# A change to a kernel

A Trainium2 kernel in raw Bass. Each change is traced through the code before it is run; then its result is given, and at the end why.

## The inputs

From the reference program:

~~~python
D_MODEL = 1024
BATCH = 1
SEQ = 1024
DEPTH = 1
DEC_BATCH = 8
DEC_SEQ = 4
PAST_LEN = 1024
PAGE_SIZE = 128
A_HEADS = 8
A_HEAD_DIM = 64
A_ROT_DIM = A_HEAD_DIM // 4
A_PATTERNS = ((128, 1), (512, 4), (2048, 16))
A_MAX_WINDOW = 2048
A_WIDTH = A_HEADS * A_HEAD_DIM
B_HEADS = 8
B_NOPE_DIM = 64
B_ROPE_DIM = 32
B_V_DIM = 64
B_Q_LORA = 384
B_KV_LORA = 256
D_FF = 4 * D_MODEL
PLE_DIM = 256
ROPE_THETA = 500000.0
RMS_EPS = 1e-6
Q_BLOCK = 128
IN_SPLITS = (A_WIDTH, A_WIDTH, A_WIDTH, B_Q_LORA, B_KV_LORA, B_ROPE_DIM, D_MODEL, D_MODEL)
D_IN = sum(IN_SPLITS)
kernel_name = 'hybrid_dilated_mla_decoder_step'
_drawn_inputs = setup_inputs
def setup_inputs(seed: int = 0) -> dict:
    key = jax.random.key(seed)
    ks = jax.random.split(key, 26)
    n_pages = PAST_LEN // PAGE_SIZE
    n_used = DEC_BATCH * n_pages
    n_phys = (5 * n_used + 3) // 4
    wb = min(A_MAX_WINDOW, PAST_LEN)
    f32 = jnp.float32
    def nrm(k, shape, scale=1.0):
        return jax.random.normal(k, shape, f32) * scale
    def gain(k, shape):
        return 1.0 + 0.05 * jax.random.normal(k, shape, f32)
    page_table = jax.random.permutation(ks[6], n_phys)[:n_used].reshape(DEC_BATCH, n_pages).astype(jnp.int32)
    return {
        'x_prompt': nrm(ks[0], (BATCH, SEQ, D_MODEL)),
        'x_sample': nrm(ks[1], (DEC_BATCH, DEC_SEQ, D_MODEL)),
        'cache_win_k': nrm(ks[2], (DEPTH, DEC_BATCH, wb, A_HEADS, A_HEAD_DIM)),
        'cache_win_v': nrm(ks[3], (DEPTH, DEC_BATCH, wb, A_HEADS, A_HEAD_DIM)),
        'cache_ckv': nrm(ks[4], (DEPTH, n_phys, PAGE_SIZE, B_KV_LORA)),
        'cache_kpe': nrm(ks[5], (DEPTH, n_phys, PAGE_SIZE, B_ROPE_DIM)),
        'page_table': page_table,
        'p_prompt': nrm(ks[7], (DEPTH, BATCH, SEQ, PLE_DIM)),
        'p_sample': nrm(ks[8], (DEPTH, DEC_BATCH, DEC_SEQ, PLE_DIM)),
        'g_mix': gain(ks[9], (DEPTH, D_MODEL)),
        'w_in': nrm(ks[10], (DEPTH, D_MODEL, D_IN), D_MODEL ** -0.5),
        'g_q': gain(ks[11], (DEPTH, B_Q_LORA)),
        'w_uq': nrm(ks[12], (DEPTH, B_Q_LORA, B_HEADS * (B_NOPE_DIM + B_ROPE_DIM)), B_Q_LORA ** -0.5),
        'g_kv': gain(ks[13], (DEPTH, B_KV_LORA)),
        'w_uk': nrm(ks[14], (DEPTH, B_KV_LORA, B_HEADS, B_NOPE_DIM), B_KV_LORA ** -0.5),
        'w_uv': nrm(ks[15], (DEPTH, B_KV_LORA, B_HEADS, B_V_DIM), B_KV_LORA ** -0.5),
        'w_oa': nrm(ks[16], (DEPTH, A_WIDTH, D_MODEL), A_WIDTH ** -0.5),
        'w_ob': nrm(ks[17], (DEPTH, B_HEADS * B_V_DIM, D_MODEL), (B_HEADS * B_V_DIM) ** -0.5),
        'w_o': nrm(ks[18], (DEPTH, D_MODEL, D_MODEL), D_MODEL ** -0.5),
        'g_ffn': gain(ks[19], (DEPTH, D_MODEL)),
        'w_up': nrm(ks[20], (DEPTH, D_MODEL, D_FF), D_MODEL ** -0.5),
        'w_down': nrm(ks[21], (DEPTH, D_FF, D_MODEL), D_FF ** -0.5),
        'g_ple': gain(ks[22], (DEPTH, D_MODEL)),
        'w_ple_gate': nrm(ks[23], (DEPTH, D_MODEL, D_MODEL), D_MODEL ** -0.5),
        'w_ple': nrm(ks[24], (DEPTH, PLE_DIM, D_MODEL), PLE_DIM ** -0.5),
        'g_final': gain(ks[25], (D_MODEL,)),
    }
def setup_inputs(seed=0):
    import zlib
    import numpy as np
    out = dict(_drawn_inputs(seed))
    spreads = {}
    factors = {'cache_kpe': 3.624, 'g_q': 8.0, 'g_ple': 22.136}
    for name, (base, spread) in spreads.items():
        noise = np.random.default_rng([zlib.crc32(name.encode()), seed]).standard_normal(out[name].shape)
        drawn = base * np.exp(spread * noise) if base else spread * noise
        out[name] = __import__('jax').numpy.asarray(drawn.astype(out[name].dtype))
    for name, factor in factors.items():
        out[name] = (out[name] * factor).astype(out[name].dtype)
    return out
~~~

## The kernel

This version passes the check below. Parts that the changes do not touch are left out, as marked.

~~~python
import itertools
from contextlib import ExitStack
import numpy as np
import concourse.bass as bass
from concourse import mybir
F32 = mybir.dt.float32
F32R = mybir.dt.float32r
I32 = mybir.dt.int32
ALU = mybir.AluOpType
ACT = mybir.ActivationFunctionType
P = 128
D = 1024
# ... lines 13 to 20 left out
KD = D // P
# ... lines 22 to 190 left out
    half = g.nhalf[:out.shape[0], :].to_broadcast(list(out.shape))
    pool.tensor_tensor(out, out, half, ALU.pow).then_inc(done, 1)
def project_natural(g):
# ... lines 194 to 248 left out
    def low_part(eng, b, ks):
        n = BLK_COLS[b][1]
        return eng.tensor_tensor(w_lo[:, b % 2, ks, :n], w_st[:, ks, :n], w_hi[:, b % 2, ks, :n].bitcast(F32), ALU.subtract)
    halves = (slice(0, KD // 2), slice(KD // 2, KD))
    parts_to = lambda b: b + 2
    with nc.Block() as block:
# ... lines 255 to 326 left out
        def _(pool):
            for n in range(2 * NT):
# ... lines 329 to 331 left out
                pool.tensor_tensor(g.h_lo[where], hg[:, n % 2, :, :ROWS[t]], g.h_hi[where].bitcast(F32),
                                   ALU.subtract).then_inc(lo_done, 1)
# ... lines 334 to 552 left out
def rotate(dve, x, half, cos, sin, ra, rb, heads, step, at, done, turn):
# ... lines 554 to 563 left out
    dve.tensor_tensor(x1, ra[:, 0], rb[:, 0], ALU.subtract).then_inc(step, 1)
# ... lines 565 to 585 left out
def in_pairs(eng, n, body, peel=True):
# ... lines 587 to 634 left out
    before = lambda n, odd: len(range(odd, n, 2))
# ... lines 636 to 894 left out
def project_latents(g):
# ... lines 896 to 916 left out
    with nc.Block() as block:
# ... lines 918 to 924 left out
        def _(pool):
            pool.memset(q_nat[:, :, :].rearrange("p b (a e) -> p b a e", e=QW)[:, :, :, BH:P], 0.0).then_inc(clear, 1)
            for t in range(NT):
# ... lines 928 to 931 left out
                pool.tensor_tensor(cq_lo[:, t % 2, :, :r], cq_x[:, t % 2, :, :r], cq_hi[:, t % 2, :, :r].bitcast(F32),
                                   ALU.subtract).then_inc(cq_lo_s, 1)
                if t < NT - 1:
                    toks = slice(t * P, t * P + r)
                    pool.wait_ge(ck_hi_s, t + 1)
                    pool.tensor_tensor(ckv_lo[:, :, toks], g.ckv_t[:, :, toks], ckv_hi[:, :, toks].bitcast(F32),
                                       ALU.subtract).then_inc(ck_lo_s, 1)
# ... lines 939 to 944 left out
                if t < NT - 1:
# ... lines 946 to 949 left out
                    pool.tensor_tensor(lo[part], w[part], hi[part].bitcast(F32), ALU.subtract).then_inc(w_lo_s, 1)
# ... lines 951 to 1114 left out
        def _(dve):
            def low_query_weights(k):
                dve.wait_ge(uq_hi_s, k + 1)
                dve.tensor_tensor(uq_lo[:, k, :], g.w_uq_sb[:, k, :], uq_hi[:, k, :].bitcast(F32), ALU.subtract).then_inc(uq_lo_s, 1)
# ... lines 1119 to 1137 left out
            def rotate_queries(t):
# ... lines 1139 to 1150 left out
                dve.tensor_tensor(x1, ra[:r, 0], rb[:r, 0], ALU.subtract).then_inc(l_step, 1)
# ... lines 1152 to 1185 left out
def attend_latent(g, ahead):
# ... lines 1187 to 1215 left out
    with nc.Block() as block:
# ... lines 1217 to 1269 left out
        def _(dve):
# ... lines 1271 to 1289 left out
            def take(s):
# ... lines 1291 to 1296 left out
                dve.tensor_tensor(g.o_lo[place], src, g.o_hi[place].bitcast(F32), ALU.subtract).then_inc(o_got, 1)
# ... lines 1298 to 1361 left out
def attend_window(g, window):
# ... lines 1363 to 1374 left out
    late_hi_s = sem("late_hi")
# ... lines 1376 to 1382 left out
    with nc.Block() as block:
# ... lines 1384 to 1470 left out
        def _(dve):
# ... lines 1472 to 1486 left out
            def take(n):
# ... lines 1488 to 1493 left out
                dve.tensor_tensor(place(g.o_lo), src, place(g.o_hi).bitcast(F32), ALU.subtract).then_inc(o_got, 1)
# ... lines 1495 to 1497 left out
            for s in range(N):
                if s == N // 2:
                    late = (slice(None), slice(0, H // 2), slice(SEQ, T))
                    dve.tensor_copy(g.o_hi[late], g.o_late[:, :, :]).then_inc(late_hi_s, 1)
                    dve.wait_ge(late_hi_s, 1)
                    dve.tensor_tensor(g.o_lo[late], g.o_late[:, :, :], g.o_hi[late].bitcast(F32), ALU.subtract)
# ... lines 1504 to 1531 left out
    x, half = divmod(m, 2)
# ... lines 1533 to 1585 left out
def attend_latent_sample(g, ahead, window):
# ... lines 1587 to 1626 left out
        x, half = divmod(job, 2)
# ... lines 1628 to 1636 left out
        half = (odd - probs_at[b]) % 2
# ... lines 1638 to 1642 left out
    with nc.Block() as block:
# ... lines 1644 to 1813 left out
        def _(dve):
# ... lines 1815 to 1819 left out
                                         in1=mask[:, :], scale=-1.0, scalar=-FLOOR, op0=ALU.add, op1=ALU.min,
                                         accum_out=top[:, b, 0:1]).then_inc(s_got, 1)
            def invert(b):
                dve.wait_ge(e_done, b + 1)
                dve.reciprocal(top[:, b, 3:4], top[:, b, 2:3]).then_inc(inv_done, 1)
            def take_new(b):
                dve.wait_ge(pt_full, b + 1)
                dve.tensor_copy(prob_t[:TDEC, NPAGE, :], g.bank[:TDEC, 2, P:2 * P]).then_inc(new_got, 1)
            def take_values(b):
                dve.wait_ge(o_full, b + 1)
                dve.wait_ge(inv_done, b + 1)
                if b >= 1:
                    dve.wait_ge(ot_full, b)
                dve.tensor_scalar(o_nat[:, :], g.bank[:, 7, :KL], top[:, b, 3:4], None, ALU.mult).then_inc(o_taken, 1)
            def take_result(b):
                dve.wait_ge(ot_full, b + 1)
                dve.tensor_copy(o_t[:, :, BATCH * b:BATCH * (b + 1), :].rearrange("p k s c -> p k (s c)"),
                                g.bank[:, 7, KL:].rearrange("p (k c) -> p k c", k=2)).then_inc(ot_got, 1)
            for s in batch(0):
                take_keys(dve.tensor_copy, dve, s, 1)
            dve.wait_ge(mask_in, 16 * BATCH)
            largest(0)
            take_keys(dve.tensor_copy, dve, 4, 1)
            take_keys(dve.tensor_copy, dve, 5, 1)
            invert(0)
            take_probs(dve.tensor_copy, dve, 0, 1)
            take_new(0)
            take_keys(dve.tensor_copy, dve, 6, 1)
            take_values(0)
            take_keys(dve.tensor_copy, dve, 7, 1)
            take_result(0)
            largest(1)
            for m in (1, 3):
                take_window(dve.tensor_copy, dve, m)
            invert(1)
            take_probs(dve.tensor_copy, dve, 1, 1)
            take_new(1)
            take_window(dve.tensor_copy, dve, 5)
            take_values(1)
            take_window(dve.tensor_copy, dve, 7)
            take_result(1)
            take_window(dve.tensor_copy, dve, 9)
            dve.wait_ge(uv_full, 1)
            for odd in range(2):
                lo = E * odd
                src = g.bank[lo:lo + E, odd, :P].rearrange("p (a c) -> p a c", a=4)
                place = (slice(lo, lo + E), slice(H // 2, H), slice(SEQ, T))
                dve.tensor_copy(g.o_hi[place], src).then_inc(o_hi_s, 1)
                dve.wait_ge(o_hi_s, odd + 1)
                dve.tensor_tensor(g.o_lo[place], src, g.o_hi[place].bitcast(F32), ALU.subtract)
            for m in (11, 13, 15):
                take_window(dve.tensor_copy, dve, m)
HALF = T // 2
CW = HALF // 2
NP = FF // (2 * P)
Q = 4 * P
PRODUCTS = ("p1", "p2", "p6", "p5", "p7", "p3", "p4")
DOWN = ("d0", "d1", "d2", "d3")
# ... lines 1878 to 1883 stand in the diff
TAKES = {True: ("c22+x", "c21+p3", "c22+p5", "c22f", "c21+p5", "c21f", "c12+x", "c12f", "c11+p2", "c11f"),
         False: ("c11+p2", "c11f", "c22+x", "c22f", "c21+z", "c21f", "c12f")}
SUMS = {True: ("t3", "t1", "t2", "t4"), False: ("t1", "t2", "t3", "t4")}
def program_of_products():
    order = [(0, name) for name in ("p1", "p7", "p6", "p3", "p5", "p4", "p2")]
    for i in range(1, LAST):
        order += [(i, name) for name in PRODUCTS[:2] + DOWN + PRODUCTS[2:]]
    order += [(LAST, name) for name in PRODUCTS[:2] + ("d0",) + PRODUCTS[2:]]
    return order + [(LAST, "d1"), (NP, "d0"), (LAST, "d2"), (NP, "d1"), (LAST, "d3"), (NP, "d2"), (NP, "d3")]
ORDER = program_of_products()
ENTRY = {key: n for n, key in enumerate(ORDER)}
ENDS = list(itertools.accumulate(6 if name in DOWN else 1 for _, name in ORDER))
DONE = dict(zip(ORDER, ENDS))
ENDS_OF_CHUNKS = 6 * sum(name in DOWN for _, name in ORDER)
CHUNK = dict(zip(ORDER, itertools.accumulate([0] + [6 if name in DOWN else 0 for _, name in ORDER[:-1]])))
def bank_of(i, name):
    if i == 0:
        return {"p1": 0, "p6": 0, "p4": 0, "p7": 2, "p3": 2, "p5": 4, "p2": 6}[name]
    x = 2 * (i % 2)
    return {"p1": x, "p6": x, "p7": x, "p4": x, "p2": 2 - x, "p5": 4, "p3": 4}[name]
def loads_of(n):
    if n >= 4:
        quad = "w21" if n == 4 else "w22"
        return [(i, quad) for i in range(NP)] + [(NP, "d2" if n == 4 else "d3")]
    j = n % 2
    own, downs = ("w11", "w12")[j], ("d0", "d2") if j == 0 else ("d1", "d3")
    keys = []
    for i in range(NP + 1):
        if i == NP:
            keys += [(NP, ("d0", "d1")[j])] if n >= 2 else []
        elif i % 2 == n // 2:
            keys.append((i, own))
        elif i:
            keys += [(i, name) for name in downs]
    return keys
QUAD = {key: (n, at) for n in range(6) for at, key in enumerate(loads_of(n))}
def takes_until(i, label):
    return sum(len(TAKES[j == 0]) for j in range(i)) + TAKES[i == 0].index(label) + 1
def copies_until(i, name):
    return sum(len(COPIES[j == 0]) for j in range(i)) + COPIES[i == 0].index(name) + 1
def quads_until(i, name):
    return 4 * i + QUADS[i == 0].index(name) + 1
def sums_until(i, name):
    return 4 * i + SUMS[i == 0].index(name) + 1
class Step:
    def __init__(self, g, kind, w, act, out=None, gain=None, per_unit=3):
        self.kind, self.w, self.act, self.out, self.gain, self.per_unit = kind, w, act, out, gain, per_unit
        self.prev = g.steps[-1] if g.steps else None
        self.unit, self.chunk, self.turn, self.part, self.square = g.units, g.chunks, g.turns, g.parts, 2 * NCH * KD
        g.steps.append(self)
        g.units += KD
        g.chunks += per_unit * KD
        g.turns += KD // 2 * (2 if kind == "merge" else 1)
        g.parts += NCH * KD if out else 0
def run_tail(g):
    nc = g.nc
    room = Room(nc, RM)
# ... lines 1941 to 1947 left out
    g.k_hi, g.k_lo, g.k_sum = [], [], []
# ... lines 1949 to 1974 left out
    g.wp_hi = room("w_ple_hi", [P, 2, D], F32R)
    g.wp = Room(nc, room.next)("w_ple_sb", [P, 2, D])
    g.wp_lo = room("w_ple_lo", [P, 2, D], F32R)
# ... lines 1978 to 1985 left out
    (g.hg_s, g.hi_s, g.lo_s, g.sq_s, g.acc_s, g.clear_s, g.x_in, g.sum_s, g.stat_s, g.mean_s, g.root_s,
     g.diag_s, g.bc_s, g.bc_got, g.p_in, g.wp_in, g.p_hi_s, g.p_lo_s, g.wp_lo_s, g.sig_s, g.px_s, g.pdone_s, g.y_full) = map(g.sem, (
         "t_hg", "t_hi", "t_lo", "t_sq", "t_acc", "t_clear", "t_x_in", "t_sum", "t_stat", "t_mean", "t_root",
         "t_diag", "t_bc", "t_bc_got", "t_p_in", "t_wp_in", "t_p_hi", "t_p_lo", "t_wp_lo", "t_sig", "t_px", "t_pdone", "t_y_full"))
    (g.k_sum_s, g.k_hi_s, g.k_lo_pool, g.k_lo_dve, g.late_hi_s, g.late_lo_dve, g.late_lo_pool) = map(g.sem, (
# ... lines 1991 to 2005 left out
    with nc.Block() as block:
        @block.sync
        def _(sp):
# ... lines 2009 to 2023 left out
            sp.wait_ge(g.m_done, DONE[LAST, "p4"])
            sp.dma_start(g.wp[:, :, :], g.w_ple[0].rearrange("(k p) c -> p k c", p=P)).then_inc(g.wp_in, 16)
# ... lines 2026 to 2116 left out
            dve.memset(g.stat[:, :], float(D)).then_inc(g.stat_s, 1)
            copy_sums(dve, g, 3)
            take_y(g, dve, 1)
        @block.scalar
        def _(act):
            for q in range(2):
                load_gates(act, g, 0, q)
            def merge_pair(i, last=False):
                for q in range(6):
                    act.wait_ge(g.hg_s, i * 6 + merge.part + q + 1)
                    act.activation(chunk_of(z[0], i, q), g.hg[:, q % 2:q % 2 + 1, :], ACT.Copy).then_inc(g.hi_s, 1)
                    if last and q == 2:
                        high_of_weights(act, g, 0)
                    if not (last and q >= 4):
                        load_gates(act, g, i + (q + 2) // 6, (q + 2) % 6, i * 6 + q + 1)
            merge_pair(0)
            with act.Fori(1, KD // 2 - 1) as i:
                merge_pair(i)
            merge_pair(KD // 2 - 1, last=True)
            high_of_weights(act, g, 1)
            for m in range(KD):
                high_of_unit(act, g, m)
            round_mlp(act, g)
            def ple_pair(i):
                def sigmoid(q):
                    act.wait_ge(g.free, i * 12 + ple.chunk + 2 * q + 1)
                    act.activation(g.sig[:, q % 2, :], g.ple_tmp[:, q % 2, :], ACT.Sigmoid).then_inc(g.sig_s, 1)
                def square(q):
                    act.wait_ge(g.px_s, i * 6 + q + 1)
                    act.wait_ge(g.acc_s, i * 6 + 2 * NCH * KD + q)
                    act.activation(g.sq[:, :].unsqueeze(1), chunk_of(g.x, i, q), ACT.Square).then_inc(g.sq_s, 1)
                if first(i):
                    for q in range(3):
                        sigmoid(q)
                    for q in range(3):
                        square(q)
                for q in range(3 if first(i) else 0, 6):
                    sigmoid(q)
                    square(q)
            in_pairs(act, KD, ple_pair)
            take_y(g, act, 0)
def take_output_unit(dve, g, m):
    st = g.out_step
    for c in range(NCH):
        n = NCH * m + c
        x = g.x[:, m:m + 1, c * CH:(c + 1) * CH]
        bank = (NCH * (m % 2) + c) % 6
        dve.wait_ge(g.full, st.chunk + n + 1)
        dve.tensor_tensor(x, g.bank[:, bank:bank + 1, :CH], x, ALU.add).then_inc(g.free, 1)
        if m < KD - 1 or c < NCH - 1:
            add_square(dve, g, g.rstd_bc, c, n + 1)
        if m == KD - 1 and c == 1:
            sum_weights(dve, g, 0, "t3")
            sum_weights(dve, g, 0, "t1")
    dve.wait_ge(g.free, st.chunk + NCH * (m + 1))
    k = m % 4
    near, far = g.x[:, k, :HALF], g.x[:, k, HALF:]
# ... lines 2174 to 2191 stand in the diff
        act.wait_ge(g.full, g.out_step.chunk + NCH * KD)
    act.wait_ge(g.k_sum_s, 3 * k + 5)
    act.activation(g.k_hi[4][:, k, :], g.c[C_NAMES[k]][:, :], ACT.Copy).then_inc(g.late_hi_s, 1)
def late_part(g, n, half):
    ks, cols = slice(2 * half, 2 * half + 2), {5: slice(0, HALF), 6: slice(HALF, T)}[n]
    return g.x[:, 4 + 2 * half:6 + 2 * half, cols], g.k_hi[n][:, ks, :], g.k_lo[n][:, ks, :]
def high_late(act, g, n, half):
    src, hi, _ = late_part(g, n, half)
# ... lines 2200 to 2206 stand in the diff
    act.wait_ge(g.w_loaded[j], (m // 2 + st.turn + 1) * 16)
    act.wait_ge(g.full, st.chunk - 6 if m == 0 else st.chunk + NCH * (m - 1))
    act.activation(g.out_w[0][:, j], g.w_stage[:, j], ACT.Copy).then_inc(g.out_hi, 1)
def low_of_weights(pool, g, j, m):
    pool.wait_ge(g.full, g.out_step.chunk - 6 if m == 0 else g.out_step.chunk + NCH * (m - 1))
    pool.wait_ge(g.out_hi, m + 1)
    pool.tensor_tensor(g.out_w[1][:, j], g.w_stage[:, j], g.out_w[0][:, j].bitcast(F32), ALU.subtract).then_inc(g.w_split, 1)
def square_of_chunk(act, g, m, c):
    n = NCH * m + c
    act.wait_ge(g.free, g.out_step.chunk + n + 1)
    if n:
        act.wait_ge(g.acc_s, n)
    act.activation(g.sq[:, :].unsqueeze(1), g.x[:, m:m + 1, c * CH:(c + 1) * CH], ACT.Square).then_inc(g.sq_s, 1)
def high_of_unit(act, g, m):
    for c in range(NCH):
        if m == KD - 1 and c == 0:
            gain_first(act, g, 0, "w11")
            high_entry(act, g, 0, "p1")
            gain_first(act, g, 0, "w12")
        if m == KD - 1 and c == 1:
            gain_first(act, g, 0, "w21")
            gain_first(act, g, 0, "w22")
        if m == KD - 1 and c == 2:
            high_entry(act, g, 0, "p7")
        square_of_chunk(act, g, m, c)
    if m + 2 < KD:
        high_of_weights(act, g, m + 2)
    k = m % 4
    if m < 4:
        act.activation(g.k_hi[0][:, k, :], g.x[:, m, :HALF], ACT.Copy).then_inc(g.k_hi_s, 1)
        act.wait_ge(g.k_sum_s, m + 1)
        act.activation(g.k_hi[1][:, k, :], g.k_sum[1][:, k, :], ACT.Copy).then_inc(g.k_hi_s, 1)
    elif m < KD - 1:
        for n in (2, 3):
            high_of_sum(act, g, m, n)
def high_of_sum(act, g, m, n):
    act.wait_ge(g.k_sum_s, 3 * m - 8 + n)
    act.activation(g.k_hi[n][:, m % 4, :], g.k_sum[n][:, m % 4, :], ACT.Copy).then_inc(g.k_hi_s, 1)
def low_of_unit(pool, g, m):
    k = m % 4
    for n in range(2):
        pool.wait_ge(g.k_hi_s, 2 * m + n + 1)
        which = ((0, 1) if m < 4 else (2, 3))[n]
        if which == 2:
            pool.wait_ge(g.k_sum_s, 3 * m - 5)
        src = g.x[:, m, :HALF] if which == 0 else g.k_sum[which][:, k, :]
        pool.tensor_tensor(g.k_lo[which][:, k, :], src, g.k_hi[which][:, k, :].bitcast(F32), ALU.subtract).then_inc(g.k_lo_pool, 1)
def low_of_last(dve, g, n):
    dve.wait_ge(g.k_hi_s, 2 * KD - 3 + n)
    dve.tensor_tensor(g.k_lo[n][:, 3, :], g.k_sum[n][:, 3, :], g.k_hi[n][:, 3, :].bitcast(F32), ALU.subtract).then_inc(g.k_lo_dve, 1)
def wait_slot(eng, g, i, name):
    n = ENTRY[i, name]
    if n >= 3:
        eng.wait_ge(g.m_done, ENDS[n - 3])
    else:
        eng.wait_ge(g.full, g.out_step.chunk + NCH * (KD if n else KD - 1))
def slot_of(i, name):
# ... lines 2264 to 2274 left out
def load_mlp(sp, g):
# ... lines 2276 to 2284 left out
    for i in range(NP):
        if i == 0:
# ... lines 2287 to 2292 left out
            after(i, "p5")
            load_quad(sp, g, 1, "w21")
            after(i, "p4")
# ... lines 2296 to 2310 left out
        if 0 < i < LAST:
            after(i, "p5")
# ... lines 2313 to 2317 left out
            after(i, "p4")
            load_down(sp, g, i + 1, "d1")
    after(LAST, "p5")
# ... lines 2321 to 2325 left out
    after(LAST, "p4")
# ... lines 2327 to 2334 left out
def wait_gained(eng, g, i, name):
    if (i, name) in FIRST_GAINS:
        eng.wait_ge(g.gained_first, FIRST_GAINS.index((i, name)) + 1)
    else:
        eng.wait_ge(g.gained, GAINS.index((i, name)) + 1)
# ... lines 2340 to 2351 left out
    wait_raw(pool, g, i, name)
    pool.tensor_tensor(raw, raw, g.gains[:, 1, k:k + 4].unsqueeze(2).to_broadcast([P, 4, P]), ALU.mult).then_inc(g.gained, 1)
def quad_of(g, i, name):
    return g.raw[QUAD[i, name][0]][:, :]
def sum_weights(dve, g, i, name):
    product = g.e_sum[slot_of(i, "p6")][:, :]
    if name == "t1":
        wait_gained(dve, g, i, "w11")
        wait_gained(dve, g, i, "w21")
        if i == 0:
            dve.wait_ge(g.summed, sums_until(0, "t3"))
        out, one, other = quad_of(g, i, "w21"), quad_of(g, i, "w21"), quad_of(g, i, "w11")
    elif name == "t2":
        wait_gained(dve, g, i, "w22")
        dve.wait_ge(g.summed, sums_until(i, "t1"))
        wait_slot(dve, g, i, "p6")
        out, one, other = product, quad_of(g, i, "w22"), quad_of(g, i, "w21")
    elif name == "t3" and i == 0:
        wait_gained(dve, g, i, "w21")
        wait_gained(dve, g, i, "w22")
        dve.wait_ge(g.w_split, g.out_step.unit + KD)
        out, one, other = g.raw[2][:, :], quad_of(g, i, "w22"), quad_of(g, i, "w21")
    elif name == "t3":
        dve.wait_ge(g.summed, sums_until(i, "t2"))
        dve.wait_ge(g.e_ready, ENTRY[i, "p1"] + 1)
        out, one, other = quad_of(g, i, "w11"), product, quad_of(g, i, "w11")
    else:
        wait_gained(dve, g, i, "w12")
        dve.wait_ge(g.summed, sums_until(i, "t2"))
        if i:
            dve.wait_ge(g.e_ready, ENTRY[i, "p2"] + 1)
        out, one, other = g.raw[3][:, :] if i == 0 else quad_of(g, i, "w12"), quad_of(g, i, "w12"), product
    dve.tensor_tensor(out, one, other, ALU.subtract).then_inc(g.summed, 1)
def source_of(g, i, name):
    if name in DOWN:
        return quad_of(g, i, name)
    if name == "p6":
        return g.e_sum[slot_of(i, name)][:, :]
    if i == 0 and name in ("p7", "p4"):
        return g.raw[{"p7": 2, "p4": 3}[name]][:, :]
    return quad_of(g, i, {"p1": "w11", "p2": "w12", "p5": "w21", "p7": "w11", "p3": "w22", "p4": "w12"}[name])
def high_entry(act, g, i, name):
    if name in DOWN:
        wait_raw(act, g, i, name)
    elif name in ("p1", "p2", "p3"):
        wait_gained(act, g, i, {"p1": "w11", "p2": "w12", "p3": "w22"}[name])
    else:
        act.wait_ge(g.summed, sums_until(i, {"p5": "t1", "p6": "t2", "p7": "t3", "p4": "t4"}[name]))
    if name != "p6":
        wait_slot(act, g, i, name)
    act.activation(g.e_hi[slot_of(i, name)][:, :], source_of(g, i, name), ACT.Copy).then_inc(g.e_hi_s, 1)
def low_entry(pool, g, i, name):
    s = slot_of(i, name)
    pool.wait_ge(g.e_hi_s, ENTRY[i, name] + 1)
    if name == "p6":
        pool.wait_ge(g.summed, sums_until(i, "t4"))
    pool.tensor_tensor(g.e_lo[s][:, :], source_of(g, i, name), g.e_hi[s][:, :].bitcast(F32), ALU.subtract).then_inc(g.e_ready, 1)
# ... lines 2409 to 2419 stand in the diff
            scale_quad(pool, g, i, "w21")
        low_entry(pool, g, i, "p2")
        if i == LAST:
            scale_quad(pool, g, i, "w22")
        low_entry(pool, g, i, "d0")
        if i < LAST:
            scale_quad(pool, g, i, "w21")
            scale_quad(pool, g, i, "w22")
        if i < LAST:
            for name in DOWN[1:]:
                low_entry(pool, g, i, name)
            scale_quad(pool, g, i + 1, "w11")
        low_entry(pool, g, i, "p6")
        if i < LAST:
            scale_quad(pool, g, i + 1, "w12")
        for name in PRODUCTS[3:]:
            low_entry(pool, g, i, name)
def split_last(pool, g, stage, split, at):
    low_entry(pool, g, LAST, "d1")
    pool.wait_ge(g.taken, takes_until(LAST, "c12f"))
# ... lines 2440 to 2445 stand in the diff
            low_entry(pool, g, LAST, "d3")
            low_entry(pool, g, NP, "d2")
        if m == 4:
            low_entry(pool, g, NP, "d3")
            low_of_gate(pool, g, 0)
        low_of_unit_input(pool, g, m, g.h3_lo_s)
def split_ple(pool, g, stage, split, j, n):
    one = g.ones[:, 0:1].unsqueeze(2).to_broadcast([P, KD, P])
    pool.tensor_tensor(stage[:, j], stage[:, j], g.gains[:, 2, :].unsqueeze(2).to_broadcast([P, KD, P]), ALU.mult).then_inc(g.ple_gained, 1)
    pool.wait_ge(g.ple_gained, n - g.steps[-1].unit)
    pool.tensor_tensor(split[:, j, 0], stage[:, j], one, ALU.mult).then_inc(g.w_hi, 1)
    pool.wait_ge(g.w_hi, n - KD)
    pool.tensor_tensor(split[:, j, 1], stage[:, j], split[:, j, 0].bitcast(F32), ALU.subtract).then_inc(g.w_split, 1)
def multiply_product(pe, g, i, name):
    s, n, bank = slot_of(i, name), TOKENS[name], bank_of(i, name)
    onto = name in ("p6", "p4") or (i > 0 and name in ("p7", "p3"))
    w, v = (x[s][:, :].rearrange("p (k c) -> p k c", k=4) for x in (g.e_hi, g.e_lo))
    pe.wait_ge(g.e_ready, ENTRY[i, name] + 1)
    for c in range(2):
        out, cols = g.bank[:, bank + c, :CW], slice(c * CW, (c + 1) * CW)
        for k in range(4):
            a, b = g.k_hi[n][:, k, cols], g.k_lo[n][:, k, cols]
            pe.matmul(out, w[:, k], a, start=k == 0 and not onto, stop=False, skip_group_check=onto)
            pe.matmul(out, w[:, k], b, start=False, stop=False, skip_group_check=onto)
            last = pe.matmul(out, v[:, k], a, start=False, stop=k == 3, skip_group_check=onto)
    last.then_inc(g.m_done, 1)
def multiply_down(pe, g, i, name):
    s, first_chunk = slot_of(i, name), CHUNK[i, name]
    w, v = (x[s][:, :].rearrange("p (k c) -> p k c", k=2) for x in (g.e_hi, g.e_lo))
    a_hi, a_lo = g.a[1 if i == NP else 0]
    pe.wait_ge(g.e_ready, ENTRY[i, name] + 1)
    if name == "d0":
        pe.wait_ge(g.a_lo_s, 4 * i)
    for q in range(6):
        n = first_chunk + q
        unit, c = slice(q // 3 * P, (q // 3 + 1) * P), q % 3
        if q == -first_chunk % 4 and (name == "d0" and i <= LAST or (i, name) == (LAST, "d1")):
            done = LAST if name == "d1" else i - 1
            pe.wait_ge(g.taken, takes_until(done, "c21+z" if done else "c11+p2"))
        if n >= 4:
            pe.wait_ge(g.x_added, n - 3)
        out, cols = g.bank[:, 4 + n % 4, :CH], slice(c * CH, (c + 1) * CH)
        for k in range(2):
            pe.matmul(out, w[:, k, unit], a_hi[:, k, cols], start=k == 0, stop=False)
            pe.matmul(out, w[:, k, unit], a_lo[:, k, cols], start=False, stop=False)
            last = pe.matmul(out, v[:, k, unit], a_hi[:, k, cols], start=False, stop=k == 1)
        last.then_inc(g.m_done, 1)
def multiply_mlp(pe, g):
    st = g.out_step
    for i, name in ORDER:
        if name in DOWN:
            multiply_down(pe, g, i, name)
            continue
        if i == 0:
            if name == "p1":
                pe.wait_ge(g.free, st.chunk + NCH * KD - 4)
                pe.wait_ge(g.k_lo_pool, 8)
            elif name == "p7":
                pe.wait_ge(g.free, st.chunk + NCH * KD - 2)
            elif name == "p6":
# ... lines 2506 to 2514 left out
            elif name == "p5":
                pe.wait_ge(g.stat_s, 2)
                pe.wait_ge(g.late_lo_dve, 4)
            elif name == "p4":
                spread_products(pe, g, 0, 3, CW, takes_until(0, "c21+p3"))
                pe.wait_ge(g.taken, takes_until(0, "c22+x"))
                pe.wait_ge(g.late_lo_dve, 6)
            elif name == "p2":
                pe.wait_ge(g.bc_got, 2)
                pe.wait_ge(g.late_lo_pool, 2)
        elif name == "p1":
            if i == 1:
                pe.wait_ge(g.bc_got, 3)
            pe.wait_ge(g.taken, takes_until(i - 1, "c21+p3" if i == 1 else "c11+p2"))
        elif name == "p2":
            pe.wait_ge(g.taken, takes_until(i - 1, "c12+x" if i == 1 else "c12f"))
        elif name == "p6":
            pe.wait_ge(g.copied_c, copies_until(i, "c11"))
        elif name == "p5":
            chunks = 24 * i if i < LAST else 24 * (LAST - 1) + 6
            pe.wait_ge(g.x_added, max(n + 1 for n in range(chunks - 4, chunks) if n % 4 < 2))
        elif name == "p7":
            pe.wait_ge(g.copied_c, copies_until(i, "c21"))
        elif name == "p3":
            pe.wait_ge(g.copied_c, copies_until(i, "c22"))
        elif name == "p4":
            pe.wait_ge(g.taken, takes_until(i, "c22+x"))
        multiply_product(pe, g, i, name)
def halves_of(g, bank):
    return g.bank[:, bank:bank + 2, :CW]
def halved(x):
    return x.rearrange("p (b c) -> p b c", b=2)
def take(dve, g, i, label):
    at, name = takes_until(i, label), label[:3]
    c = g.c[name][:, :]
    t = int(name[2]) - 1
    rstd = g.rstd_bc[:, t * HALF:(t + 1) * HALF]
    if label[3] == "f":
        if i > 0 and name == "c12":
            dve.wait_ge(g.m_done, DONE[i, "p4"])
            dve.wait_ge(g.a_lo_s, quads_until(i - 1, name))
            dve.scalar_tensor_tensor(halved(c), halves_of(g, bank_of(i, "p4")), 0.0, halved(rstd), ALU.max, ALU.mult).then_inc(g.taken, 1)
            return
        dve.wait_ge(g.taken, at - 1)
        if i == 0:
            dve.wait_ge(g.bc_got, 3)
        dve.scalar_tensor_tensor(c, c, 0.0, rstd, ALU.max, ALU.mult).then_inc(g.taken, 1)
        return
    product = {"x": {"c12": "p4", "c22": "p6" if i == 0 else "p7"}.get(name), "z": "p3"}.get(label[4:], label[4:])
    dve.wait_ge(g.m_done, DONE[i, product])
    dve.wait_ge(g.copied_c, copies_until(i, "c21" if (i, label) == (0, "c22+x") else name))
    dve.wait_ge(g.taken, at - 1)
    dve.tensor_tensor(halved(c), halved(c), halves_of(g, bank_of(i, product)), ALU.add).then_inc(g.taken, 1)
def place_of(g, i, name, part):
    mh, th = int(name[1]) - 1, int(name[2]) - 1
    return g.a[1 if i == LAST else 0][part][:, mh, th * HALF:(th + 1) * HALF]
def low_quad(dve, g, i, name):
    dve.wait_ge(g.a_hi_s, quads_until(i, name))
    dve.tensor_tensor(place_of(g, i, name, 1), g.c[name][:, :], place_of(g, i, name, 0).bitcast(F32), ALU.subtract).then_inc(g.a_lo_s, 1)
def add_down(dve, g, i, name, qs=range(6)):
    for q in qs:
        n = CHUNK[i, name] + q
        m, c = 2 * int(name[1]) + q // 3, q % 3
        x = g.x[:, m, c * CH:(c + 1) * CH]
# ... lines 2579 to 2594 stand in the diff
    take_factors(dve, g, 0, 3, CW)
    for label in ("c22f", "c21+p5", "c21f"):
        take(dve, g, 0, label)
    low_quad(dve, g, 0, "c22")
    for label in ("c12+x", "c12f"):
        take(dve, g, 0, label)
    low_quad(dve, g, 0, "c21")
    for label in ("c11+p2", "c11f"):
        take(dve, g, 0, label)
    low_quad(dve, g, 0, "c12")
    low_quad(dve, g, 0, "c11")
    for i in range(1, NP):
        if i == LAST:
            for name in ("t1", "t2", "t3", "t4"):
                sum_weights(dve, g, i, name)
        take(dve, g, i, "c11+p2")
        take(dve, g, i, "c11f")
        if i < LAST:
            add_down(dve, g, i, "d0")
            sum_weights(dve, g, i, "t1")
            add_down(dve, g, i, "d1")
            add_down(dve, g, i, "d2", (0,))
            for name in ("t2", "t3", "t4"):
                sum_weights(dve, g, i, name)
            add_down(dve, g, i, "d2", range(1, 6))
            add_down(dve, g, i, "d3")
            low_quad(dve, g, i, "c11")
        else:
            add_down(dve, g, i, "d0")
        take(dve, g, i, "c22+x")
        take(dve, g, i, "c22f")
        if i == LAST:
            low_quad(dve, g, i, "c11")
        low_quad(dve, g, i, "c22")
        take(dve, g, i, "c21+z")
        take(dve, g, i, "c21f")
        take(dve, g, i, "c12f")
        low_quad(dve, g, i, "c21")
        if i == LAST:
            add_down(dve, g, LAST, "d1", (0, 1))
        low_quad(dve, g, i, "c12")
    dve.memset(g.stat[:, :], float(D)).then_inc(g.stat_s, 1)
    add_down(dve, g, LAST, "d1", range(2, 6))
    dve.wait_ge(g.clear_s, 2)
# ... lines 2639 to 2646 stand in the diff
        if m == 4:
            add_down(dve, g, LAST, "d3")
        add_down(dve, g, NP, name, range(m % 2 * 3, m % 2 * 3 + 3))
        if m:
            add_last_squares(dve, g, m - 1)
    low_of_unit_input(dve, g, KD - 1, g.h3_lo_last)
    add_last_squares(dve, g, KD - 1)
def add_last_squares(dve, g, m):
    dve.wait_ge(g.sq_s, NCH * (KD + m + 1))
    if m:
        dve.wait_ge(g.acc_s, NCH * (KD + m))
    dve.tensor_tensor(g.rstd_bc[:, :], g.rstd_bc[:, :], g.squares_of[:, :], ALU.add).then_inc(g.acc_s, NCH)
def low_of_unit_input(eng, g, m, done):
    eng.wait_ge(g.h3_hi_s, m + 1)
    eng.tensor_tensor(g.h3[1][:, m, :], g.x[:, m, :], g.h3[0][:, m, :].bitcast(F32), ALU.subtract).then_inc(done, 1)
def copy_c(act, g, i, name):
    product = {"c11": "p1", "c12": "p7", "c21": "p6", "c22": "p5" if i else "p7"}[name]
    act.wait_ge(g.m_done, DONE[i, product])
    if i:
        act.wait_ge(g.a_lo_s, quads_until(i - 1, name))
    else:
        act.wait_ge(g.late_lo_dve, LATE.index(C_NAMES.index(name)) + 1)
    act.activation(halved(g.c[name][:, :]), halves_of(g, bank_of(i, product)), ACT.Copy).then_inc(g.copied_c, 1)
def square_quad(act, g, i, name):
    act.wait_ge(g.taken, takes_until(i, name + "f"))
    act.activation(g.c[name][:, :], g.c[name][:, :], ACT.Square).then_inc(g.a_sq, 1)
def high_quad(act, g, i, name):
    act.wait_ge(g.a_sq, quads_until(i, name))
    if i:
        act.wait_ge(g.m_done, DONE[(i, "p5") if i == LAST else (i, "d3")])
# ... lines 2677 to 2698 stand in the diff
    gain_first(act, g, 1, "w12")
    high_entry(act, g, 1, "p1")
    for name in ("c22", "c21"):
        square_quad(act, g, 0, name)
        high_quad(act, g, 0, name)
    high_entry(act, g, 1, "p2")
    square_quad(act, g, 0, "c12")
    high_quad(act, g, 0, "c12")
    high_entry(act, g, 1, "d0")
    square_quad(act, g, 0, "c11")
    high_quad(act, g, 0, "c11")
    for i in range(1, NP):
        copy_c(act, g, i, "c11")
        if i < LAST:
            high_entry(act, g, i, "d1")
            high_entry(act, g, i, "d2")
        else:
            high_entry(act, g, i, "p6")
            high_entry(act, g, i, "p5")
        square_quad(act, g, i, "c11")
        if i < LAST:
            for name in ("d3", "p6", "p5"):
                high_entry(act, g, i, name)
        high_entry(act, g, i, "p7")
        if i < LAST:
            high_quad(act, g, i, "c11")
        copy_c(act, g, i, "c21")
        high_entry(act, g, i, "p3")
        copy_c(act, g, i, "c22")
        high_entry(act, g, i, "p4")
        if i == LAST:
            high_quad(act, g, i, "c11")
        high_entry(act, g, *((i + 1, "p1") if i < LAST else (LAST, "d1")))
        square_quad(act, g, i, "c22")
        high_quad(act, g, i, "c22")
        high_entry(act, g, *((i + 1, "p2") if i < LAST else (NP, "d0")))
        square_quad(act, g, i, "c21")
        high_quad(act, g, i, "c21")
        high_entry(act, g, *((i + 1, "d0") if i < LAST else (LAST, "d2")))
        square_quad(act, g, i, "c12")
        high_quad(act, g, i, "c12")
    act.wait_ge(g.wp_in, 16)
    act.activation(g.wp_hi[:, :, :], g.wp[:, :, :], ACT.Copy).then_inc(g.p_hi_s, 1)
    act.wait_ge(g.p_in, 16)
    act.activation(g.p_hi[:, :, :], g.p_t[:, :, :], ACT.Copy).then_inc(g.p_hi_s, 1)
    high_entry(act, g, NP, "d1")
    for m in range(KD):
        if m == 2:
            high_entry(act, g, LAST, "d3")
            high_entry(act, g, NP, "d2")
        if m == 4:
            high_entry(act, g, NP, "d3")
            act.wait_ge(g.e_ready, ENTRY[LAST, "d3"] + 1)
            high_of_gate(act, g, 0)
        act.wait_ge(g.x_added, CHUNK[NP, f"d{m // 2}"] + m % 2 * 3 + 3)
        act.activation(g.h3[0][:, m, :], g.x[:, m, :], ACT.Copy).then_inc(g.h3_hi_s, 1)
        if m:
            act.wait_ge(g.acc_s, NCH * (KD + m))
# ... lines 2757 to 2767 left out
def low_of_gate(pool, g, m):
    pool.wait_ge(g.w_hi, g.steps[-1].unit + m + 1 - KD)
    pool.tensor_tensor(g.ple_w[:, m, 1], g.ple_stage[:, m], g.ple_w[:, m, 0].bitcast(F32), ALU.subtract).then_inc(g.w_split, 1)
# ... lines 2771 to 2781 left out
    for half, w in enumerate((g.w_oa, g.w_ob)):
# ... lines 2783 to 2789 left out
def split_weights(pool, g, j, n):
# ... lines 2791 to 2793 left out
    pool.tensor_tensor(g.wu_lo[:, j], g.w_stage[:, j], g.wu_hi[:, j].bitcast(F32), ALU.subtract).then_inc(g.w_split, 1)
def low_parts(pool, g, st, i, j):
    if not st.out:
        return
    for c in range(NCH):
        q = 3 * j + c
        pool.wait_ge(g.hi_s, i * 6 + st.part + q + 1)
        pool.tensor_tensor(chunk_of(st.out[1], i, q), g.hg[:, q % 2:q % 2 + 1, :], chunk_of(st.out[0], i, q).bitcast(F32),
                           ALU.subtract).then_inc(g.lo_s, 1)
# ... lines 2803 to 2811 left out
        for half in range(2):
# ... lines 2813 to 2851 left out
def embed_unit(pe, g, st, m):
# ... lines 2853 to 2868 left out
    def embedding(c):
# ... lines 2870 to 2874 left out
        for k in range(2):
            w, v = g.wp_hi[:, k, m * P:(m + 1) * P], g.wp_lo[:, k, m * P:(m + 1) * P]
# ... lines 2877 to 2881 left out
    if m == 0:
        pe.wait_ge(g.wp_lo_s, 1)
# ... lines 2884 to 2914 left out
def copy_feature_sums(dve, g):
    dve.wait_ge(g.sum_s, 1)
    dve.wait_ge(g.stat_s, 1)
    dve.tensor_copy(g.stat[:, :NT - 1], g.bank[:, 5, :NT - 1])
    dve.tensor_copy(g.stat[:NS, NT - 1:], g.bank[:NS, 5, NT - 1:NT]).then_inc(g.stat_s, 1)
# ... lines 2920 to 2962 left out
        half = rot // 2
# ... lines 2964 to 2991 left out
~~~

## The check

Each version is built for the chip and then run in the instruction-level simulator with its race detector on. The run must end, and the outputs must be finite and agree with the reference within bounds. A version can fail by a data race, a semaphore race, a deadlock, NaN or inf, wrong values, a read of memory that it has not written, or a refusal by the build. The simulator fills memory that was never written with NaN and refuses most reads of bytes that still belong to an earlier tile. The race detector takes semaphore waits and drains, with what follows from them, as order. Queue order serves between TensorE's matmuls and transposes, except in the row-tile case below; on another engine it does not order a compute instruction's write after an earlier compute instruction's read, whatever the distance. It also counts as data races, when nothing orders them, two engines on one PSUM bank and 32-partition quadrant, reads included; two matmuls from different row tiles of one tiling mode into one bank and quadrant; and two Pool instructions in which different Q7 cores both read or both write the same 16 partitions, the cores being counted from each operand's start partition. A wait on an engine's compute instruction covers its earlier compute instructions. Most reads of SBUF or PSUM bytes last written under another tensor's name are refused, padding included.

## Change 1, to the kernel above

~~~diff
--- before.py
+++ after.py
@@ -1878,6 +1878,7 @@
 TOKENS = {"p1": 0, "p7": 1, "p6": 2, "p3": 3, "p5": 4, "p2": 5, "p4": 6}
 LAST = NP - 1
 LATE = (0, 1, 3, 2)
+LATE_HIGHS = (0, 1, 3, (5, 0), 2, (6, 0), (6, 1), (5, 1))
 C_NAMES = ("c11", "c12", "c21", "c22")
 QUADS = {True: ("c22", "c21", "c12", "c11"), False: ("c11", "c22", "c21", "c12")}
 COPIES = {True: ("c11", "c12", "c22", "c21"), False: ("c11", "c21", "c22")}
@@ -2174,18 +2175,20 @@
     if m < 4:
         dve.tensor_tensor(g.k_sum[1][:, k, :], near, far, ALU.subtract).then_inc(g.k_sum_s, 1)
         return
+    if m == KD - 1:
+        sum_weights(dve, g, 0, "t2")
+        sum_weights(dve, g, 0, "t4")
     both = g.c[C_NAMES[k]]
     dve.tensor_tensor(both[:, :], far, g.x[:, m, HALF:], ALU.add).then_inc(g.k_sum_s, 1)
     dve.wait_ge(g.k_sum_s, 3 * m - 7)
     dve.tensor_tensor(g.k_sum[2][:, k, :], both[:, :], near, ALU.subtract).then_inc(g.k_sum_s, 1)
     if m == KD - 1:
-        sum_weights(dve, g, 0, "t2")
-        sum_weights(dve, g, 0, "t4")
         low_of_both(dve, g, 0)
+        low_of_last(dve, g, 2)
     dve.wait_ge(g.k_sum_s, 3 * m - 6)
     dve.tensor_tensor(g.k_sum[3][:, k, :], g.x[:, m, :HALF], g.k_sum[2][:, k, :], ALU.subtract).then_inc(g.k_sum_s, 1)
 def low_of_both(dve, g, k):
-    dve.wait_ge(g.late_hi_s, LATE.index(k) + 1)
+    dve.wait_ge(g.late_hi_s, LATE_HIGHS.index(k) + 1)
     dve.tensor_tensor(g.k_lo[4][:, k, :], g.c[C_NAMES[k]][:, :], g.k_hi[4][:, k, :].bitcast(F32), ALU.subtract).then_inc(g.late_lo_dve, 1)
 def high_of_both(act, g, k):
     if k == 0:
@@ -2200,7 +2203,7 @@
     act.activation(hi, src, ACT.Copy).then_inc(g.late_hi_s, 1)
 def low_late(eng, g, n, half, done):
     src, hi, lo = late_part(g, n, half)
-    eng.wait_ge(g.late_hi_s, {6: 5, 5: 7}[n] + half)
+    eng.wait_ge(g.late_hi_s, LATE_HIGHS.index((n, half)) + 1)
     eng.tensor_tensor(lo, src, hi.bitcast(F32), ALU.subtract).then_inc(done, 1)
 def high_of_weights(act, g, m):
     st, j = g.out_step, m % 2
@@ -2409,11 +2412,12 @@
 def split_mlp(pool, g):
     for n in range(7):
         low_entry(pool, g, *ORDER[n])
-        if ORDER[n][1] == "p4":
+        if ORDER[n][1] == "p5":
+            low_late(pool, g, 5, 0, g.late_lo_pool)
             pool.wait_ge(g.stat_s, 2)
             inverse_root(pool, g, g.stat[:, :], g.stat[:, :], 1.0 / D, g.mean_s, 1, g.root_s)
-            for half in range(2):
-                low_late(pool, g, 5, half, g.late_lo_pool)
+        if ORDER[n][1] == "p4":
+            low_late(pool, g, 5, 1, g.late_lo_pool)
     for i in range(1, NP):
         low_entry(pool, g, i, "p1")
         if i == LAST:
@@ -2440,6 +2444,8 @@
     pool.memset(g.rstd_bc[:, :], 0.0).then_inc(g.clear_s, 1)
     low_entry(pool, g, NP, "d0")
     low_entry(pool, g, LAST, "d2")
+    pool.wait_ge(g.p_hi_s, 1)
+    pool.tensor_tensor(g.wp_lo[:, :, :], g.wp[:, :, :], g.wp_hi[:, :, :].bitcast(F32), ALU.subtract).then_inc(g.wp_lo_s, 1)
     low_entry(pool, g, NP, "d1")
     for m in range(KD - 1):
         if m == 2:
@@ -2579,16 +2585,15 @@
         dve.wait_ge(g.m_done, DONE[i, name] - 5 + q)
         dve.tensor_tensor(x, g.bank[:, 4 + n % 4, :CH], x, ALU.add).then_inc(g.x_added, 1)
 def accumulate_mlp(dve, g):
-    low_of_last(dve, g, 2)
     add_square(dve, g, g.rstd_bc, NCH - 1, NCH * KD)
     low_of_both(dve, g, 1)
     low_of_last(dve, g, 3)
     low_of_both(dve, g, 3)
     low_of_both(dve, g, 2)
+    copy_feature_sums(dve, g)
     low_late(dve, g, 6, 0, g.late_lo_dve)
     low_late(dve, g, 6, 1, g.late_lo_dve)
     take(dve, g, 0, "c22+x")
-    copy_feature_sums(dve, g)
     make_factors(dve, g, 0)
     take(dve, g, 0, "c21+p3")
     take(dve, g, 0, "c22+p5")
@@ -2639,8 +2644,6 @@
     for m in range(KD):
         name = f"d{m // 2}"
         if m == 2:
-            dve.wait_ge(g.p_hi_s, 1)
-            dve.tensor_tensor(g.wp_lo[:, :, :], g.wp[:, :, :], g.wp_hi[:, :, :].bitcast(F32), ALU.subtract).then_inc(g.wp_lo_s, 1)
             add_down(dve, g, LAST, "d2")
             dve.wait_ge(g.p_hi_s, 2)
             dve.tensor_tensor(g.p_lo[:, :, :], g.p_t[:, :, :], g.p_hi[:, :, :].bitcast(F32), ALU.subtract).then_inc(g.p_lo_s, 1)
@@ -2677,22 +2680,22 @@
     act.activation(place_of(g, i, name, 0), g.c[name][:, :], ACT.Copy).then_inc(g.a_hi_s, 1)
 def round_mlp(act, g):
     high_of_both(act, g, 0)
+    high_entry(act, g, 0, "p6")
     high_of_sum(act, g, KD - 1, 2)
-    high_entry(act, g, 0, "p6")
     copy_c(act, g, 0, "c11")
     high_of_both(act, g, 1)
     high_of_sum(act, g, KD - 1, 3)
     high_entry(act, g, 0, "p3")
     high_of_both(act, g, 3)
+    high_entry(act, g, 0, "p5")
     copy_c(act, g, 0, "c12")
+    high_late(act, g, 5, 0)
     copy_c(act, g, 0, "c22")
     high_of_both(act, g, 2)
-    high_entry(act, g, 0, "p5")
     high_late(act, g, 6, 0)
     high_late(act, g, 6, 1)
     copy_c(act, g, 0, "c21")
     high_entry(act, g, 0, "p4")
-    high_late(act, g, 5, 0)
     high_late(act, g, 5, 1)
     high_entry(act, g, 0, "p2")
     gain_first(act, g, 1, "w11")
~~~

### Trace

1. Hunks, in order.
 - `LATE_HIGHS` is added: the Act increment order of `late_hi_s`.
 - `take_output_unit`, m = 7: `t2`, `t4` (`e_sum`, `raw[3]`, `summed`) move ahead of the `both` sum, and `low_of_last(2)` moves in from `accumulate_mlp` (`k_hi_s`, `k_lo_dve`). `low_of_both` uses the new index.
 - `low_late`: its wait uses the new index.
 - `split_mlp`: `low_late(5,0)` and the inverse root go after p5's low entry; `low_late(5,1)` goes after p4's.
 - `split_last`: Pool now makes `wp_lo` (`p_hi_s`, `wp_lo_s`).
 - `accumulate_mlp`: `low_of_last(2)` leaves and `copy_feature_sums` (PSUM bank 5, `stat`, `stat_s`) comes earlier. DVE loses `wp_lo`.
 - `round_mlp`: p6 before the sum-2 high, p5 before copy c12, late (5,0) before copy c22.

2. `late_hi_s` values. New Act order: both 0 → 1, both 1 → 2, both 3 → 3, late (5,0) → 4, both 2 → 5, late (6,0) → 6, (6,1) → 7, (5,1) → 8. The tuple `(0, 1, 3, (5, 0), 2, (6, 0), (6, 1), (5, 1))` gives exactly these with `index + 1`. One engine makes all eight increments, so no wait can be met by a different one.

3. `late_lo_dve`. DVE runs both 0, 1, 3, 2, then (6,0), (6,1): values 1 to 6. `copy_c` waits `LATE.index(...) + 1`: c11 → 1, c12 → 2, c22 → 3, c21 → 4. These match; `LATE` stays correct for the lows although the highs have another order. PE waits 4 at p5 and 6 at p4, also matching.

4. DVE at m = 7. Does `t2` wait on something behind it? It needs w22 and w21 gained (Act at c == 1 of the last unit), `t1` (DVE at c == 1), and through `wait_slot` (ENTRY 2) `full >= chunk + 24`. DVE has already consumed chunk 24. `t4` needs w12, gained at c == 0, and `summed` 3. Between the old and new places stand only waits that DVE's own `k_sum_s` increments meet, so no cross-engine order is lost for `raw[3]` or `e_sum`.

5. `k_sum_s`: 4 after m = 3; m = 7 gives 14, 15, 16. The wait 3·7−7 = 14 guards `both`, and 15 guards `k_sum[2]`. `high_of_sum(7,2)` waits 21−8+2 = 15 and n = 3 waits 16. The same increments keep the same numbers.

6. Can `low_of_last(2)` before `k_sum[3]` deadlock? It waits `k_hi_s >= 15`. The count is 8 for m < 4, plus 6 for m = 4..6, so 15 is `high_of_sum(7,2)`. Ahead of that on Act: the square of chunk 23 (`free` at +24, `acc_s` 23, both already made by DVE); `high_of_both(0)` (`full` at +24, `k_sum_s` 5); `high_entry` p6 (`summed` 3, no slot wait). DVE has done `t2` by then. Act then needs `k_sum_s` 15, already issued by DVE. Nothing there needs 16 or `acc_s` 24. No cycle; this depends on `t2` standing ahead of `low_of_last(2)`, which it does.

7. Entry order. `high_entry` runs p1, p7, p6, p3, p5, p4, p2, equal to `ORDER`, so `e_hi_s` counts hold. p5's slot wait is `m_done >= 2` (p7), the same product that copy c12 needs. p4 waits `m_done >= 3`. p7 on PE needs its entry and `free` only, so the earlier p5 cannot block.

8. Overwriting c11 in `copy_c`: Act's earlier read is ordered by `late_hi_s` 1 → DVE low → `late_lo_dve` 1, and DVE's `k_sum[2]` read precedes that low on DVE. c12 follows the same chain with value 2, c22 with 3, c21 with `late_hi_s` 5 and `late_lo_dve` 4. Closed.

9. Late (5,0) on Act: `activation(hi, src)` with src `x[:, 4:6, :HALF]`, hi `k_hi[5][:, 0:2]`. x there is complete, and `add_down` first changes x at i = 1. Earlier tenants of `k_hi[5]`: its allocation is left out. On Act it now follows `full >= chunk + 24`, `m_done >= 2` and `late_lo_dve >= 2`, where formerly `m_done >= 3` and `late_lo_dve >= 4` stood before it. The output step's matmul operands are finished under the first wait. A tenant read after `late_lo_dve` 2, such as `k_sum[3]` by `low_of_last(3)`, would not be covered, but no printed line places one there.

10. Pool. `low_late(5,0)` waits 4, which Act reaches after copy c12 (p7 done). `low_late(5,1)` waits 8, after Act's p4 high, which needs only `m_done` 3 and `summed` 4. The preceding copy c21 needs p6 and `late_lo_dve` 4. `late_lo_pool` reaches 2 before PE's p2 wait. Closed.

11. `copy_feature_sums` earlier: is `sum_s` reachable? Its PE producer is among left-out lines, before p5, because p5 (banks 4, 5) waits `stat_s >= 2`. DVE has by then issued every square (`acc_s` 24), `late_lo_dve` 4 and both `k_lo_dve`; these let Act do copies c11, c12, c22, c21, and p3 uses banks 2 and 3 that c12/c22 free. What DVE still owes, `late_lo_dve` 5 and 6 and `taken` 1, is asked for by the printed p4 clause, after p5. Bank 5 is read before p5 may write, so no bank conflict appears either.

12. The inverse root waits `stat_s` 2 with Pool's p6, p3 and p5 lows already issued, so PE has what it needs to reach the sum. p4's low waits behind the root, but DVE's copy does not need p4. `make_factors` still follows the copy on DVE, and the Pool root follows `stat_s` 2.

13. `wp_lo` on Pool. `g.wp = Room(nc, room.next)(...)` followed by `g.wp_lo = room("w_ple_lo", ...)` suggests that both start at one address, making this an in-place subtraction. Shapes and patterns are equal, so each element is read where its result lands. The Trainium skill's overlap warning concerns partial overlap in DVE's two-port modes; here Pool has exact overlap. All operands are in SBUF, as Pool requires, and start at partition 0, so each Q7 core touches its own partitions.

14. Its order: Act waits `wp_in` 16, reads wp into `wp_hi`, and increments `p_hi_s` to 1; Pool waits 1, covering the DMA, Act's read and `wp_hi`. PE waits `wp_lo_s` 1 at m == 0 of `embed_unit`. DVE's remaining wait `p_hi_s` 2 still guards `p_lo`.

15. Could that Pool wait hang? Act reaches `p_hi_s` 1 after (LAST, d2)'s high and before (NP, d1)'s. Pool's next low, (NP, d1), needs a later Act instruction anyway. The wp load waits only on `m_done` of (LAST, p4) in the printed lines, and the lows for d1, d0, d2 precede the new wait. No cycle.

16. Forecast: counts, entry order and dependencies close. The riskiest access is the earlier write of `k_hi[5]`, whose printed cover is `act.wait_ge(g.full, g.out_step.chunk + NCH * KD)` ahead of it in `high_of_both(0)`; its allocation and the PE sum's left-out place leave some doubt. A pass is expected.

Verdict before the run: it passes the check (chance of passing: 85 in 100).

### Result

The version failed with a data race.

~~~text
RaceCondition: Single-core race (core 0)
READ(k_sum2_12576) without proper synchronization with prior op WRITE(k_lo2_12577) which is DVE instruction #1313, but this READ is only synchronized with DVE instructions through #1311.
Prior Instruction I-21383 : DVE TensorTensor wait:S[k_hi]>=15 out=[dt.float32r@k_lo2_12577_set+1584:[[2112, 128], [1, 528]]] in=[dt.float32@k_sum2_12576_set+1584:[[2112, 128], [1, 528]], dt.float32@k_hi2_12575_set+1584:[[2112, 128], [1, 528]]] op=AluOpType.subtract  update:S[k_lo_dve]++1
Current Instruction I-21385 : DVE TensorTensor wait:S[k_sum]>=15 out=[dt.float32@k_sum3_12579_set+1584:[[2112, 128], [1, 528]]] in=[dt.float32@x_res_12630_set+7392:[[8448, 128], [1, 528]], dt.float32@k_sum2_12576_set+1584:[[2112, 128], [1, 528]]] op=AluOpType.subtract  update:S[k_sum]++1
~~~

## Trying a fix

`k_lo2` and `k_sum2` name the same bytes: the message gives `+1584`, slice k = 3, for the write of `k_lo2_12577` and the read of `k_sum2_12576`. `low_of_last(dve, g, 2)` therefore subtracts in place. Change 1 calls it before the subtraction that forms `k_sum[3]` from `k_sum[2]`, so that read (I-21385, waiting `k_sum` 15) meets the low part instead of the sum. A semaphore between them would order the wrong value. The low must follow the last read, whose increment is 16: 4 from m < 4 and 3 each for m = 4 to 7. Queue order does not cover a write after a DVE read, and `k_hi` 15 does not imply `k_sum` 16. `low_of_unit` already waits `3 * m - 5` for this. The call stays in `take_output_unit`, after `k_sum[3]`.

~~~diff
--- before.py
+++ after.py
@@ -2185,7 +2185,8 @@
     if m == KD - 1:
         low_of_both(dve, g, 0)
-        low_of_last(dve, g, 2)
     dve.wait_ge(g.k_sum_s, 3 * m - 6)
     dve.tensor_tensor(g.k_sum[3][:, k, :], g.x[:, m, :HALF], g.k_sum[2][:, k, :], ALU.subtract).then_inc(g.k_sum_s, 1)
+    if m == KD - 1:
+        low_of_last(dve, g, 2)
 def low_of_both(dve, g, k):
     dve.wait_ge(g.late_hi_s, LATE_HIGHS.index(k) + 1)
@@ -2256,4 +2257,5 @@
         pool.tensor_tensor(g.k_lo[which][:, k, :], src, g.k_hi[which][:, k, :].bitcast(F32), ALU.subtract).then_inc(g.k_lo_pool, 1)
 def low_of_last(dve, g, n):
+    dve.wait_ge(g.k_sum_s, 3 * KD - 8)
     dve.wait_ge(g.k_hi_s, 2 * KD - 3 + n)
     dve.tensor_tensor(g.k_lo[n][:, 3, :], g.k_sum[n][:, 3, :], g.k_hi[n][:, 3, :].bitcast(F32), ALU.subtract).then_inc(g.k_lo_dve, 1)
~~~

The in-place low now waits for `k_sum` 16, made by the read it must follow, and for `k_hi` 15, made by Act's read of the same slice. Both producers stand ahead of it, so no cycle arises, and `k_lo_dve` keeps its order. For n = 3 the added wait is already met. The remaining risk is a second overlay hidden behind this fault, above all the earlier writes of `k_hi[5]` and `k_lo[5]`, whose allocations are left out. Chance of passing: 77 in 100.

The patched version passed the check.

The run bears out the cause, and the patched version was not run on a chip. The sharing shows in the report, which pairs a read of `k_sum2_12576` with a write of `k_lo2_12577`; `+1584` alone is only the same offset in each tensor. The patch cures the fault. It gives up the low part's place ahead of `k_sum[3]`, though the call stays in `take_output_unit`; with the caller left out, how much advance remains is not visible. The need for the added wait is not proven by the run; for n = 3 it adds nothing.

## Why change 1 failed

The rule that decides the case, from the check and from the meaning of an in-place split: the low part may replace its source only after every reader of the source value, and that write must be ordered after another engine's reads by a semaphore wait or a drain, or by what follows from them.

Before the change the call stood at the head of `accumulate_mlp`, behind the subtraction that reads the sum. What ordered it there, beyond position on DVE, is not visible in the printed lines; the patch prints a wait for it.

A chip would be harmed (not run): `k_sum[3]` would subtract low parts, with perhaps some stale elements, since the Trainium skill's VectorE page says its drain does not make a same-engine read after write safe.

The trace in hindsight. Step 6 asked of the moved `low_of_last(2)` only whether it could deadlock, and step 5 checked that counts kept their numbers; its wait for 15 does guard the making of `k_sum[2]`, but not against the moved write, which comes after increment 15. Neither asked what the call writes and whether `k_sum[3]`, now behind it, still needs those bytes. Separate storage for `k_lo[2]` and `k_sum[2]` was assumed.

The printed code gave the sharing away in `low_of_unit`: `if which == 2: pool.wait_ge(g.k_sum_s, 3 * m - 5)`. For m = 4 that is 7, the increment of `k_sum[3]`; the wait on `k_hi_s` already implies `k_sum[2]` is made. A Pool write of `k_lo[2]` has reason to wait for `k_sum[3]` only if it destroys what that subtraction reads. The moved call stood before the matching increment for m = 7; the patched version waits for it.

Step 13 suspected just this in-place layout for `wp_lo` and did not carry it to `k_lo[2]`. Step 16 stated that dependencies close, which was false, and ranked `k_hi[5]` as the riskiest access; the failure was elsewhere.

To carry over. When a split's low part is moved ahead of another reader of its source, check whether the low part is stored over the source. A sibling's otherwise needless wait for that reader, as in `low_of_unit`, is one sign.
